# A change to a kernel

A Trainium2 kernel in raw Bass. Each change is traced through the code before it is run; then its result is given, and at the end why.

## The inputs

From the reference program:

~~~python
D_MODEL = 1024
BATCH = 1
SEQ = 512
DEPTH = 2
MLA_HEADS = 8
MLA_NOPE = 64
MLA_ROPE = 32
MLA_V = 64
Q_LORA = 384
KV_LORA = 256
MLA_WIDTH = MLA_HEADS * MLA_V
DIL_PAIRS = ((128, 1), (512, 4), (2048, 16))
DIL_GROUPS = 3
DIL_HEADS = 8
DIL_HD = 64
DIL_WIDTH = DIL_HEADS * DIL_HD
ROT_DIM = DIL_HD // 4
MIX_WIDTH = MLA_WIDTH + DIL_WIDTH
ROPE_THETA = 500000.0
Q_BLOCK = 128
EPS = 1e-6
IN_SPLITS = (Q_LORA, KV_LORA, MLA_ROPE, MLA_WIDTH, 3 * DIL_GROUPS * DIL_WIDTH, DIL_WIDTH)
IN_WIDTH = Q_LORA + KV_LORA + MLA_ROPE + MLA_WIDTH + 3 * DIL_GROUPS * DIL_WIDTH + DIL_WIDTH
GRID_W = 64
CTX_LEN = 256
N_Q_HEADS = 8
N_KV_HEADS = 2
HEAD_DIM = 64
Q_PER_KV = N_Q_HEADS // N_KV_HEADS
ATTN_WIDTH = N_Q_HEADS * HEAD_DIM
KV_WIDTH = N_KV_HEADS * HEAD_DIM
ROPE_THETA_2 = 10000.0
POOL_WINDOWS = (2, 4, 8, 16)
POOL_GROUP = 128
POOL_WIDTH = POOL_GROUP * len(POOL_WINDOWS)
SG_GROUPS = 4
SG_GROUP_WIDTH = 128
SG_CHUNK = 128
SG_WIDTH = SG_GROUPS * SG_GROUP_WIDTH
CONV_K = 3
def setup_inputs(seed=0):
    out = dict(first_inputs(seed))
    for name, value in second_inputs(seed + 1).items():
        if name != "x":
            out[name + "_2"] = value
    return out
def setup_inputs(seed=0):
    import zlib
    import numpy as np
    out = dict(_drawn_inputs(seed))
    spreads = {}
    factors = {'norm_g': 8.0,
     'q_norm_g': 8.0,
     'kv_norm_g': 8.0,
     'ctx_2': 5.451,
     'q_gain_2': 8.0,
     'k_gain_2': 8.0,
     'sg_gain_2': 4.651,
     'router_g_b_2': 20.897,
     'router_e_b_2': 22.484,
     'sg_b_2': 3.356}
    for name, (base, spread) in spreads.items():
        noise = np.random.default_rng([zlib.crc32(name.encode()), seed]).standard_normal(out[name].shape)
        drawn = base * np.exp(spread * noise) if base else spread * noise
        out[name] = __import__('jax').numpy.asarray(drawn.astype(out[name].dtype))
    for name, factor in factors.items():
        out[name] = (out[name] * factor).astype(out[name].dtype)
    return out
~~~

## The kernel

This version passes the check below. Parts that the changes do not touch are left out, as marked.

~~~python
import concourse.bass as bass
import numpy as np
from concourse import mybir
from contextlib import ExitStack
F32 = mybir.dt.float32
BF16 = mybir.dt.bfloat16
I32 = mybir.dt.int32
ALU = mybir.AluOpType
ACT = mybir.ActivationFunctionType
AX = mybir.AxisListType
ds = bass.ds
P = 128
S, D = 512, 1024
NT, KD = S // P, D // P
# ... lines 15 to 39 left out
def first_block(nc, d, keep, stack, sems):
    ident, prmT, gB, mT, ones, eps = (keep[n] for n in ("ident", "prmT", "gB", "mT", "ones", "eps"))
    psA, psT, psSO = (keep[n] for n in ("psA", "psT", "psSO"))
    psS, psO = psSO[:, 0:3, :].rearrange("p a n -> p (a n)"), psSO[:, 3, :]
    def sb(name, shape, dt=F32):
        return stack.enter_context(nc.sbuf_tensor(name, shape, dt))
    def sem(name):
        return sems.enter_context(nc.semaphore(name))
# ... lines 48 to 74 left out
    qtab = sb("qtab", [P, 2, S])
# ... lines 76 to 129 left out
    gb_copied = sem("gb_copied")
    mrow_ready = sem("mrow_ready")
# ... lines 132 to 138 stand in the diff
        return q < 2 * MODW // 512 and (q * 512 % MODW) // D in (2, 5)
    def rows(at):
        return slice(HD * at, HD * at + HD)
    def tile(t):
        return slice(t * P, (t + 1) * P)
# ... lines 144 to 159 left out
    def width(slot, n):
        return ring[:, slot, 0:KD * n].rearrange("p (k n) -> p k n", k=KD)
    def eighths(slot, at, n):
        return ring[:, slot, at:at + KD * n].rearrange("p (k n) -> p k n", k=KD)
    uq_v = ring[:, 0, 0:3 * 1024].rearrange("p (k n) -> p k n", k=3)
    ukv_v = [ring[:, slot, 3072:4096] for slot in (1, 2)]
# ... lines 166 to 168 left out
    QK_SLOT = (((1, 0, 1, 2), (2, 0, 2, 2), (1, 0, 1, 3)), ((2, 0, 2, 3), (1, 0, 1, 4), (2, 0, 2, 4)),
# ... lines 170 to 174 left out
    with nc.Block() as block:
        @block.sync
        def _(sp):
            def load(slot, src, n):
                sp.dma_start(ring[:, slot, 0:n], src).then_inc(w_loaded[slot], 16)
            def gate_cols(src):
                sp.dma_start(ring[:, 0, 3072:4096], src).then_inc(gw_loaded, 16)
            def queries_keys(L, hp, g):
                slot, at, loaded, _ = QK_SLOT[hp][g]
                sp.dma_start(ring[:, slot, at:at + 2048], d["w_qk"][L, hp, g]).then_inc(w_loaded[loaded], 16)
# ... lines 185 to 189 left out
            for L in range(DEPTH):
# ... lines 191 to 203 left out
                if L == 0:
                    sp.dma_start(ropeM[:], d["rope_m"]).then_inc(const_loaded, 16)
                    sp.dma_start(ropeD[:], d["rope_d"]).then_inc(const_loaded, 16)
                    sp.dma_start(qtab[:], d["q_tab"]).then_inc(const_loaded, 16)
# ... lines 208 to 264 left out
        def _(pool):
# ... lines 266 to 268 left out
            def multiply(b, row, loaded):
                pool.wait_ge(m_loaded[b], loaded)
                c_all = cs[:, row * KD:(row + 1) * KD].rearrange("p (k o) -> p k o", o=1)
                for k in range(KD):
                    nc.gpsimd.tensor_tensor(wm[:, b, k], wm[:, b, k], c_all[:, k].to_broadcast([P, MCH]), ALU.mult)
                pool.drain()
                for n in (4, 2):
                    for k in range(n):
                        nc.gpsimd.tensor_tensor(wm[:, b, k], wm[:, b, k], wm[:, b, n + k], ALU.add)
                    pool.drain()
                nc.gpsimd.tensor_tensor(macc[:, b], wm[:, b, 0], wm[:, b, 1], ALU.add)
                pool.drain()
            def pair(layer, col, out, row, n):
                for b in range(2):
                    pool.dma_start(wm[:, b], first(mod_v[layer, :, :, ds(col + b * MCH, MCH)]))\
                        .then_inc(m_loaded[b], 16)
                for b in range(2):
                    multiply(b, row, 16 * n + 16)
                    pool.dma_start(d["macc"][:, ds(out + b * MCH, MCH)], macc[:, b]).then_inc(m_stored, 16)
# ... lines 288 to 290 left out
            with pool.Fori(0, DEPTH) as l:
                with pool.Fori(0, pairs) as i:
                    pair(ds(l, 1), i * (2 * MCH), l * MODW + i * (2 * MCH), 0, l * pairs + i)
# ... lines 294 to 302 stand in the diff
            for b, n in enumerate((ROWS1, ROWS2)):
                nc.tensor.transpose(psT[:, b, 0:n], prm[0:n, b, :], ident[0:n, 0:n]).then_inc(prm_turned, 1)
# ... lines 305 to 335 left out
            def project_qk(L, hp, g, c):
                slot, at, loaded, count = QK_SLOT[hp][g]
                pe.wait_ge(w_loaded[loaded], 16 * (LOADS[loaded] * L + count))
                w = eighths(slot, at, 2 * P)
                columns(PA * L + pa_qk(hp, g, c), lambda k: w[:, k, tile(c)], hT, range(KD))
            def project_v(L, hp, t):
                slot, count = (0, 2 + hp) if hp else (2, 1)
                pe.wait_ge(w_loaded[slot], 16 * (LOADS[slot] * L + count))
                tokens(PA * L + pa_v(hp, t), t, width(slot, 384), 384)
# ... lines 345 to 417 left out
            def output(L, t, half, ks):
                n = PA * L + PA_OUT + 2 * t + half
                if ks[0] == 0:
                    if t == 0:
                        pe.wait_ge(w_loaded[OUT_SLOT[half]], 16 * LOADS[OUT_SLOT[half]] * (L + 1))
                    bank_free(n)
                for k in ks:
                    m = nc.tensor.matmul(psA[:, half, :], mixT[:, k, tile(t)], width(OUT_SLOT[half], 512)[:, k, :],
                                         start=(k == 0), stop=(k == KD - 1))
                if ks[-1] == KD - 1:
                    m.then_inc(pa_ready, 1)
# ... lines 429 to 547 left out
        def _(act):
# ... lines 549 to 661 left out
            for i in range(8):
                act.wait_ge(gb_ready, i + 1)
                nc.scalar.activation(gB[:, i, :], psA[:, i % 2, :], ACT.Copy).then_inc(gb_copied, 1)
        @block.vector
        def _(dve):
# ... lines 667 to 692 left out
            def hT_half(L, t):
# ... lines 694 to 696 left out
                nc.vector.tensor_tensor(hT[:, 4:KD, tile(t)], psT[:, 1, :].rearrange("p (k n) -> p k n", k=4),
                                        gain.to_broadcast([P, 4, P]), ALU.mult).then_inc(turned_copied[1], 1)
# ... lines 699 to 705 left out
            def rotated(hp, g, c):
# ... lines 707 to 710 left out
                nc.vector.tensor_tensor(out, out, swapped[:], ALU.add).then_inc(qk_roped, 1)
# ... lines 712 to 723 left out
            def gated_out(L, k, gate, n):
                dve.wait_ge(o_ready, 2 * (8 * L + k + 1))
                dve.wait_ge(*copied_of(PA * L + n))
                nc.vector.tensor_tensor(mixT[:, k, :], psO, gate, ALU.mult).then_inc(o_copied, 1)
# ... lines 728 to 736 left out
            for L in range(DEPTH):
# ... lines 738 to 790 left out
                for hp in range(4):
                    for t in range(NT):
                        m = 16 + 4 * hp + t
                        dve.wait_ge(s_ready, 2 * (STEPS * L + m) + 2)
                        for h in range(2):
# ... lines 796 to 799 left out
                            dve.sem_inc(negm_ready, 1)
                        if t == 0 and hp == 0:
                            gated_out(L, 3, gate_a[:, 1, :], PA_MLA[3] + 2)
                        elif t == 0:
                            dve.wait_ge(o_ready, 2 * (8 * L + 4 + hp))
                            nc.vector.tensor_copy(mixT[:, 3 + hp, :], psO).then_inc(o_copied, 1)
# ... lines 806 to 824 left out
                for t in range(NT):
                    for half in range(2):
# ... lines 827 to 829 left out
                        nc.vector.tensor_tensor(piece, piece, psA[:, half, :], ALU.add).then_inc(pa_copied[half], 1)
# ... lines 831 to 865 left out
EXPERTS, EG, D_EXP = 16, 4, 256
EXP_BUFS = 4
TOP = 2
CHUNKS = (TOP * S + EXPERTS * (P - 1)) // P
THR = CHUNKS + 1
def second_block(nc, d, keep, stack, sems):
    ident, prmT, gB, mT, ones, eps = (keep[n] for n in ("ident", "prmT", "gB", "mT", "ones", "eps"))
    psA, psT, psSO = (keep[n] for n in ("psA", "psT", "psSO"))
    psS, psO = psSO[:, 0:2, :], psSO[:, 2:4, :]
    def sb(name, shape, dt=F32):
        return stack.enter_context(nc.sbuf_tensor(name, shape, dt))
    def sem(name):
        return sems.enter_context(nc.semaphore(name))
    h = sb("h", [P, NT, D])
    aT = sb("aT", [P, KD, S])
    xm = sb("xm", [P, NT, D])
# ... lines 882 to 884 left out
    def part(at, *shape):
        n = 1
        for s in shape:
            n *= s
        v = arena[:, at:at + n]
        if len(shape) == 2:
            return v.rearrange("p (a b) -> p a b", a=shape[0])
        if len(shape) == 3:
            return v.rearrange("p (a b c) -> p a b c", a=shape[0], b=shape[1])
        return v
    flat_mix = mixT[:, :, :].rearrange("p k n -> p (k n)")
    cx = flat_mix[:, 0:CT * D].rearrange("p (t n) -> p t n", t=CT)
    cxn = flat_mix[:, CT * D:2 * CT * D].rearrange("p (t n) -> p t n", t=CT)
    flat_xm = xm[:, :, :].rearrange("p t n -> p (t n)")
    counts = flat_xm[:, 2048:4096].rearrange("p (g n) -> p g n", g=4)
    qk = part(0, NT, 640)
    prob2 = part(2560, 6, KEYS_2)
    probT2 = [part(7168, KEYS_2), part(7168 + KEYS_2, KEYS_2), flat_xm[:, 0:KEYS_2], flat_xm[:, KEYS_2:2 * KEYS_2]]
# ... lines 903 to 905 left out
    hcT = part(2560, KD, CTX)
    sq = part(5632, 2, 640)
    pbuf = part(9216, 4, PAD + S + PAD)
    sums = part(11328, 2, PAD + S + PAD)
    kc = part(12384, CT, P)
    vall = part(12640, CT + NT, P)
    u_tp, v_tp, s_tp = part(0, NT, 512), part(2048, NT, 512), part(4096, NT, 512)
    hx, bg = part(6144, 4, S), part(8192, 4, S)
# ... lines 914 to 920 stand in the diff
    thr, tokid = part(tab_at + 2 * P + 256, THR), part(tab_at + 2 * P + 256 + THR, TOP * NT)
    cno = part(tab_at + 2 * P + 264 + THR, THR)
    at = tab_at + 2 * P + 264 + 2 * THR
    own, further, eno = part(at, THR), part(at + THR, EXPERTS), part(at + THR + EXPERTS, EXPERTS)
    first4 = part(at + THR + 2 * EXPERTS, EG)
    TABW = 2 * P + 264 + 3 * THR + 2 * EXPERTS + EG
    tmp_at = tab_at + TABW
    sel = part(tmp_at, TOP, NT * EXPERTS)
    cnt = part(tmp_at + 192, NT + 1, EXPERTS)
    selsum = part(tmp_at + 400 + 16 * THR, NT + 1, EXPERTS)
    nch, incl, excl = part(tmp_at + 272, EXPERTS), part(tmp_at + 288, EXPERTS), part(tmp_at + 304, EXPERTS)
    slot, ge_sum = part(tmp_at + 320, TOP * NT), part(tmp_at + 328, TOP * NT)
    at_slot = part(tmp_at + 336, NT, EXPERTS)
    prio_hot = part(tmp_at + 320, NT, EG)
    past, chunk_hot = part(tmp_at + 400, TOP * NT, THR), part(tmp_at + 400 + 8 * THR, TOP * NT, CHUNKS)
    assert tmp_at + 400 + 16 * THR + (NT + 1) * EXPERTS <= 13408
    slot_hot = part(2048, TOP * NT, P)
    big = part(0, 1024)
# ... lines 939 to 942 left out
    down_w = [wslot(at, D, 2) for at in (4096, 10240, 12288, 14336)]
# ... lines 944 to 967 left out
    left = sb("left", [P, NT])
    prod = sb("prod", [P, NT, EG, EG])
# ... lines 970 to 976 stand in the diff
    cx_loaded = sem("cx_loaded")
    tab_loaded = sem("tab_loaded")
# ... lines 979 to 984 left out
    n_xn = sem("n_xn")
# ... lines 986 to 1015 left out
    def per_layer(name, n=0):
        if n:
            return [[sem(f"{name}{l}_{b}") for b in range(n)] for l in range(DEPTH)]
        return [sem(f"{name}{l}") for l in range(DEPTH)]
    exp_loaded = per_layer("exp_loaded", EXP_BUFS)
    idx_moved = per_layer("idx_moved")
    xg_loaded = per_layer("xg_loaded", 2)
    xt_ready = per_layer("xt_ready", 2)
    xt_done = per_layer("xt_done", 2)
    gu_ready = per_layer("gu_ready")
    sg_ready = per_layer("sg_ready")
    hid_ready = per_layer("hid_ready")
    ht_ready = per_layer("ht_ready")
# ... lines 1029 to 1043 stand in the diff
    N_CTX, N_MOE, N_ODD = 4, (6, 14), 10
    ODD_SLOT = (3, 0, 1, 2, 3)
    A_KV, A_CTX, A_POOL, A_PY, A_ODD, A_S = 4, 8, 10, 14, 18, 38
    def chunks(eng):
        return eng.value_load(plan[0:1, CHUNKS + 3:], min_val=EXPERTS, max_val=CHUNKS)
    def rows(ap):
        return ap.rearrange("a p k n -> p (a k) n")
    with nc.Block() as block:
        @block.sync
        def _(sp):
# ... lines 1054 to 1075 left out
            def load_experts(l, norm):
                sp.dma_start(part(tab_at, TABW), d["moe_tab"]).then_inc(mt_loaded, 16)
                for b in range(3):
                    load_expert(l, slice(b, b + 1), b)
                for t in range(NT):
                    sp.wait_ge(n_xn, norm + t + 1)
                    sp.dma_start(d["xs"][t * P:(t + 1) * P, :], xm[:, t, :]).then_inc(xs_stored, 16)
                sp.wait_ge(r_ready, NT * (l + 1))
                load_expert(l, slice(3, 4), 3)
                sp.wait_ge(plan_ready, l + 1)
                n = chunks(sp)
                with sp.Fori(0, (CHUNKS - 1) // EXP_BUFS) as i:
                    for b in range(EXP_BUFS):
                        c = EXP_BUFS * i + b
# ... lines 1090 to 1105 stand in the diff
                sp.wait_ge(a_ready, A_ODD + 4 * i + 4)
# ... lines 1107 to 1116 stand in the diff
            nc.gpsimd.memset(pbuf[:, :, PAD + S:], 0.0).then_inc(pad_ready, 1)
            pool.wait_ge(counts_loaded, 16)
            for g, w in enumerate(POOL_W):
                pool.wait_ge(a_copied, A_POOL + g + 1)
                src, n, m, b = pbuf[:, g, :], PAD + S + PAD, 1, 0
                while m < w:
                    n -= m
                    pool.drain()
                    nc.gpsimd.tensor_tensor(sums[:, b, 0:n], src[:, 0:n], src[:, m:m + n], ALU.add)
# ... lines 1126 to 1132 left out
            def experts(l):
                def gather(c, b):
                    nc.gpsimd.tensor_copy(idx1[:, b:b + 1], idx[:, ds(c, 1)]).then_inc(idx_moved[l], 1)
                    pool.wait_ge(idx_moved[l], c - 1)
# ... lines 1137 to 1162 stand in the diff
            nc.gpsimd.memset(zc[:, :, S + 1:], 0.0).then_inc(conv_in, 1)
            experts(1)
        @block.tensor
        def _(pe):
# ... lines 1167 to 1178 left out
            def tile(t):
                return slice(t * P, (t + 1) * P)
            def turn_norm(first, norm, between=lambda t: None):
                for t in range(NT):
                    pe.wait_ge(n_xn, norm + t + 1)
# ... lines 1184 to 1188 left out
            def turn_tile(first, norm, t):
                pe.wait_ge(n_xn, norm + t + 1)
                for half in range(2):
                    turn(first + 2 * t + half, [xm[:, t, tile(4 * half + k)] for k in range(4)])
            def route(l, t):
                pe.wait_ge(t_copied, T_N2[l] + 2 * t + 2)
                for k in range(KD):
                    m = nc.tensor.matmul(psO[:, 0, t * 20:t * 20 + 20], aT[:, k, tile(t)], rtw[:, l, k, :],
                                         start=(k == 0), stop=(k == KD - 1))
                m.then_inc(r_ready, 1)
            def out_product(l, halves):
                for w, wait in halves:
                    wait()
                for t in range(NT):
# ... lines 1203 to 1210 left out
                    if t >= 1:
                        turn_tile(T_N2[l], N_MOE[l], t - 1)
                    if t >= 2:
                        route(l, t - 2)
                turn_tile(T_N2[l], N_MOE[l], 3)
                route(l, 2)
                route(l, 3)
            def experts(l):
# ... lines 1219 to 1222 left out
                for s in range(NT + 1):
                    at = s * EXPERTS
                    m = nc.tensor.matmul(psO[:, 1, at:every], ones[:] if s else tri, flat_sum[:, 0:every - at],
                                         start=(s == 0), stop=(s == NT))
# ... lines 1227 to 1235 stand in the diff
                        if not first:
                            pe.wait_ge(xt_done[l][half], c)
# ... lines 1238 to 1248 left out
                def turn_hidden(c, b):
                    pe.wait_ge(hid_ready[l], c + 1)
                    for k in range(2):
                        m = nc.tensor.transpose(psS[:, b, tile(k)], hid[:, b, tile(k)], ident[:])
                    m.then_inc(ht_ready[l], 1)
                def down(c, b, w):
                    pe.wait_ge(ht_copied[l], c + 1)
                    for half in range(2):
                        pe.wait_ge(yc_copied[l], 2 * c + half + 1)
                        for k in range(2):
                            m = nc.tensor.matmul(psO[:, half, :], hidT[:, b, tile(k)],
# ... lines 1260 to 1267 left out
                with pe.Fori(0, (CHUNKS + 1) // EXP_BUFS) as i:
                    for w in range(EXP_BUFS):
                        c, b = EXP_BUFS * i + w, w % 2
                        then, use = (w + 1) % EXP_BUFS, i + 1 + (w + 1) // EXP_BUFS
                        with pe.If(c + 2 < n):
# ... lines 1273 to 1276 left out
                        with pe.Else():
                            with pe.If(c < n):
# ... lines 1279 to 1283 left out
                pe.sem_inc(moe_done, 1)
            turn_norm(0, 0)
            pe.wait_ge(n_xn, N_CTX + CT)
# ... lines 1287 to 1372 left out
            for c, slot in enumerate(ODD_SLOT):
                if c == 0:
                    continue
                pe.wait_ge(wodd_loaded[slot], 32 if c == 4 else 16)
# ... lines 1377 to 1401 left out
        def _(act):
# ... lines 1403 to 1405 left out
            def square_rows(tiles, ready=lambda i: None, base=0):
                for i, (src, junk) in enumerate(tiles):
# ... lines 1408 to 1411 left out
                    nc.scalar.activation(r, s, ACT.Sqrt, scale=1.0 / D, bias=eps[:]).then_inc(n_rms, 1)
# ... lines 1413 to 1422 left out
            def experts(l, mul, shift):
# ... lines 1424 to 1436 left out
                                                 scale=amul[:, mul, k:k + 1], bias=mT[:, shift + k:shift + k + 1])
                    m.then_inc(xt_done[l][0], 1)
# ... lines 1439 to 1448 stand in the diff
                rows_out(1, 1)
                silu(0, 0)
                with act.Fori(0, (CHUNKS + 1) // 2) as i:
                    for b in range(2):
                        c = 2 * i + b
                        with act.If(c < n):
                            with act.If(c + 2 < n):
# ... lines 1456 to 1462 stand in the diff
            for t in range(NT):
                copy_out(t, qk[:, t, 0:512], psA[:, t % 2, :])
# ... lines 1465 to 1496 left out
            def values_out(j):
                act.wait_ge(o2_ready, NT * j + NT)
                nc.scalar.activation(mixT[:, j, :], psO[:, j % 2, :], ACT.Copy).then_inc(o2_copied, 1)
# ... lines 1500 to 1513 left out
            for t in range(NT):
                square_residual(t, lambda: act.wait_ge(h_ready, t + 1))
# ... lines 1516 to 1542 left out
        def _(dve):
            def norm_tile(norm, i, src, out):
# ... lines 1545 to 1547 left out
                nc.vector.tensor_scalar(out, src, rs2[:, i:i + 1], None, ALU.mult).then_inc(n_xn, 1)
# ... lines 1549 to 1565 left out
            def modulated(first, out, width, mul, shift):
                for k in range(KD):
                    dve.wait_ge(t_ready, first + k + 1)
                    nc.vector.tensor_scalar(out[:, k, :], psT[:, (first + k) % 2, 0:width], amul[:, mul, k:k + 1],
                                            mT[:, shift + k:shift + k + 1], ALU.mult, ALU.add).then_inc(t_copied, 1)
# ... lines 1571 to 1575 left out
            def add_output(l, mul, shift, lows):
                for t in range(NT):
                    for half in range(2):
# ... lines 1579 to 1583 left out
                        nc.vector.tensor_tensor(piece, piece, tmp, ALU.add).then_inc(y2_added, 1)
# ... lines 1585 to 1595 left out
            def route(l):
# ... lines 1597 to 1633 left out
                nc.vector.tensor_tensor(flat_sum, sel[:, 0, :], sel[:, 1, :], ALU.add).then_inc(sel_ready, 1)
# ... lines 1635 to 1647 left out
                nc.vector.tensor_tensor(wts[:], wts[:], left[:].rearrange("p (o t) -> p o t", o=1).to_broadcast([P, TOP, NT]),
                                        ALU.mult)
                dve.wait_ge(cnt_ready, l + 1)
                nc.vector.tensor_copy(cnt.rearrange("p t e -> p (t e)"), psO[:, 1, 0:(NT + 1) * EXPERTS])
# ... lines 1652 to 1654 left out
                nc.vector.tensor_tensor(out, last.rearrange("p (e o) -> p e o", o=1).to_broadcast([P, EXPERTS, NT - 1]),
                                        thr[:, 1:NT].rearrange("p (o j) -> p o j", o=1).to_broadcast([P, EXPERTS, NT - 1]), ALU.is_gt)
                dve.drain()
                nc.vector.tensor_reduce(nch, out, AX.X, ALU.add)
                dve.drain()
                out = big[:, 0:EXPERTS * EXPERTS].rearrange("p (e j) -> p e j", e=EXPERTS)
                nc.vector.tensor_tensor(out, low16, nch.rearrange("p (o j) -> p o j", o=1).to_broadcast([P, EXPERTS, EXPERTS]), ALU.mult)
                dve.drain()
                nc.vector.tensor_reduce(incl, out, AX.X, ALU.add)
                dve.drain()
                out = big[:, 0:THR * EXPERTS].rearrange("p (c e) -> p c e", c=THR)
                nc.vector.tensor_tensor(out, cno.rearrange("p (c o) -> p c o", o=1).to_broadcast([P, THR, EXPERTS]),
                                        incl.rearrange("p (o e) -> p o e", o=1).to_broadcast([P, THR, EXPERTS]), ALU.is_ge)
                nc.vector.tensor_scalar(plan[:, CHUNKS + 3:], incl[:, EXPERTS - 1:EXPERTS], float(EXPERTS), None, ALU.add)
                nc.vector.tensor_tensor(excl, incl, nch, ALU.subtract)
                dve.drain()
                nc.vector.tensor_reduce(past[:, 0, :], out, AX.X, ALU.add)
                nc.vector.tensor_tensor(excl, excl, further, ALU.add)
                dve.drain()
                nc.vector.tensor_tensor(plan[:, 0:THR], past[:, 0, :], own, ALU.add)
                nc.vector.scalar_tensor_tensor(at_slot, cnt[:, 0:NT, :], float(P),
                                               excl.rearrange("p (o e) -> p o e", o=1).to_broadcast([P, NT, EXPERTS]),
                                               ALU.is_ge, ALU.mult)
                dve.drain()
                nc.vector.scalar_tensor_tensor(at_slot, at_slot, float(P), cnt[:, 0:NT, :], ALU.mult, ALU.add)
                dve.drain()
                nc.vector.tensor_tensor(at_slot, at_slot, eno.rearrange("p (o e) -> p o e", o=1).to_broadcast([P, NT, EXPERTS]), ALU.add)
                dve.drain()
                out = big[:, 0:TOP * NT * EXPERTS]
                for i in range(TOP):
                    nc.vector.tensor_tensor(out[:, i * 64:(i + 1) * 64], sel[:, i, :], at_slot.rearrange("p t e -> p (t e)"), ALU.mult)
                dve.drain()
                nc.vector.tensor_reduce(slot, out.rearrange("p (s e) -> p s e", e=EXPERTS), AX.X, ALU.add)
                dve.drain()
                def each(x, n):
                    return x.rearrange("p (s o) -> p s o", o=1).to_broadcast([P, TOP * NT, n])
# ... lines 1691 to 1709 stand in the diff
                    dve.wait_ge(xt_ready[l][1], c + 1)
                    for k in range(4, KD):
                        m = nc.vector.tensor_scalar(xgT[:, b, k, :], psT[:, 1, (k - 4) * P:(k - 3) * P], amul[:, mul, k:k + 1],
                                                    mT[:, shift + k:shift + k + 1], ALU.mult, ALU.add)
# ... lines 1714 to 1716 left out
                    nc.vector.tensor_tensor(hid[:, b, :], sg[:, b, :], psA[:, b, D_EXP:], ALU.mult).then_inc(hid_ready[l], 1)
                def hidden_out(c, b):
# ... lines 1719 to 1729 stand in the diff
                rows_out(1, 1)
                times_up(0, 0)
                with dve.Fori(0, (CHUNKS + 1) // 2) as i:
                    for b in range(2):
                        c = 2 * i + b
                        with dve.If(c < n):
                            with dve.If(c + 2 < n):
                                rows_out(c + 2, b)
                            hidden_out(c, b)
# ... lines 1739 to 1752 stand in the diff
            for t in range(NT):
                norm_residual(0, t)
# ... lines 1755 to 1761 left out
            for t in range(NT):
                dve.wait_ge(sq_ready, t + 1)
                nc.vector.tensor_reduce(ssh[:, 10 * t:10 * t + 10], heads(sq[:, t % 2, :], 10), AX.X, ALU.add).then_inc(sq_used, 1)
            dve.wait_ge(sq_ready, 5)
            nc.vector.tensor_reduce(ssh[:, 40:44], heads(sq[:, 0, 0:CT * P], 4), AX.X, ALU.add).then_inc(sq_used, 1)
# ... lines 1767 to 1771 left out
            def across(x, n):
                return x.rearrange("p (o n) -> p o n", o=1).to_broadcast([P, n, HD])
            def down(x, n):
                return x.rearrange("p (h o) -> p h o", o=1).to_broadcast([P, n, HD])
# ... lines 1776 to 1784 left out
            for t in range(NT):
                x = heads(qk[:, t, :], 10)
                nc.vector.tensor_tensor(heads(sq[:, 0, :], 10), x, across(rope2[:, 0, t, :], 10), ALU.mult)
                for c in range(2):
# ... lines 1789 to 1793 left out
                    nc.vector.tensor_tensor(out, other, sin.to_broadcast([P, 10, 2, 16]), ALU.mult)
                dve.drain()
                m = nc.vector.tensor_tensor(x, heads(sq[:, 0, :], 10), heads(sq[:, 1, :], 10), ALU.add)
                dve.drain()
            dve.sem_inc(qk_ready, 1)
# ... lines 1799 to 1804 left out
            def maximum(u):
# ... lines 1806 to 1808 left out
                src = (psS, psA)[u % 2][:, :, :].rearrange("p a n -> p (a n)")[:, 0:KEYS_2]
                nc.vector.tensor_tensor_reduce(prob2[:, u % 6, :], src, zeros2, 1.0, 3e38, ALU.add, ALU.min,
                                               negm2[:, u % 6:u % 6 + 1])
                dve.drain()
                dve.sem_inc(negm2_ready, 1)
# ... lines 1814 to 1835 left out
                    maximum(2 * m + 4)
                    maximum(2 * m + 5)
# ... lines 1838 to 1844 stand in the diff
                    norm_residual(N_ODD, t - 1)
            modulated_high(T_ODD, 2, 3, 48, NT)
# ... lines 1847 to 1856 left out
            for t in range(NT):
                v4 = v_tp[:, t, :].rearrange("p (g n) -> p g n", g=4)
                r4 = rsh[:, 4 * t:4 * t + 4].rearrange("p (g o) -> p g o", o=1).to_broadcast([P, 4, P])
# ... lines 1860 to 1869 left out
            for i in (1, 2):
                dve.drain()
                for g in range(4):
                    nc.vector.scalar_tensor_tensor(hx[:, g, :], zc[:, g, i:i + S], tap(i, g), hx[:, g, :], ALU.mult, ALU.add)
# ... lines 1874 to 1878 left out
                nc.vector.tensor_tensor(u_tp[:, t, :], u_tp[:, t, :], s_tp[:, t, :], ALU.mult).then_inc(yc_ready, 1)
            for k in range(4):
# ... lines 1881 to 1888 stand in the diff
    pos = (16 * np.arange(32)[None, None, :] + 4 * np.arange(4)[None, :, None] + np.arange(4)[:, None, None]).reshape(4, 128)
    def rope(positions, dim, theta):
        inv = (1.0 / (np.float32(theta) ** (np.arange(0, dim, 2, dtype=np.float32) / np.float32(dim)))).astype(np.float32)
        ang = positions[..., None].astype(np.float32) * inv
        return np.cos(ang).astype(np.float32), np.sin(ang).astype(np.float32)
    def tables(positions, dim, theta):
        c, s = rope(positions, dim, theta)
        both = np.stack([np.concatenate([c, c], -1), np.concatenate([-s, s], -1)])
        return np.ascontiguousarray(both.transpose(2, 0, 1, 3))
    grid = np.arange(512).reshape(4, 128)
# ... lines 1899 to 1905 left out
    t = np.arange(512)
# ... lines 1907 to 1919 left out
    rows128, thr = np.arange(128), 24
    both = lambda a: np.broadcast_to(a, (128, a.shape[-1]))
# ... lines 1922 to 1928 stand in the diff
    out["router_b"] = np.concatenate([f["router_g_b_2"], f["router_e_b_2"]], -1)
    for n in ("ctx", "even_w_in", "even_w_out", "odd_w_in", "odd_w_out", "pool_w", "sg_w"):
        out[n] = f[n + "_2"][0]
    paired = np.arange(512).reshape(2, 4, 64).transpose(1, 0, 2).reshape(-1)
# ... lines 1933 to 1940 left out
    flat_rows = lambda a, lead: a.reshape(a.shape[:lead] + (P, -1))
# ... lines 1942 to 1967 left out
def program(nc, d, out):
    d = dict(d, out=out)
# ... lines 1970 to 1976 stand in the diff
        keep = {
            "ident": sb("ident", [P, P]),
            "prmT": sb("prmT", [P, 2, P]),
            "gB": sb("gB", [P, 8, 512]),
# ... lines 1981 to 1984 left out
        for name, banks in (("psA", 2), ("psT", 2), ("psSO", 4)):
            keep[name] = both.enter_context(nc.psum_tensor(name, [P, banks, 512], F32))
        keep["waited"] = both.enter_context(nc.semaphore("waited"))
        with ExitStack() as stack:
            first_block(nc, d, keep, stack, both)
        with ExitStack() as stack:
            second_block(nc, d, keep, stack, both)
def kernel(**inputs):
# ... lines 1993 to 1996 left out
    for name, a in layouts(inputs).items():
        arrays[f"in_{name}"] = a
        d[name] = nc.dram_tensor(f"in_{name}", a.shape, mybir.dt.from_np(a.dtype), kind="ExternalInput").ap()
    out = nc.dram_tensor("out_dram", (S, D), F32, kind="ExternalOutput").ap()
    program(nc, d, out)
    r = run_bass_kernel_spmd(nc, [arrays], core_ids=[0])
    return r.results[0]["out_dram"].reshape(1, S, D)
~~~

## The check

Each version is built for the chip and then run in the instruction-level simulator with its race detector on. The run must end, and the outputs must be finite and agree with the reference within bounds. A version can fail by a data race, a semaphore race, a deadlock, NaN or inf, wrong values, a read of memory that it has not written, or a refusal by the build. The simulator fills memory that was never written with NaN and refuses most reads of bytes that still belong to an earlier tile.

## Change 1, to the kernel above

~~~diff
--- before.py
+++ after.py
@@ -132,7 +132,6 @@
     mrow_used = sem("mrow_used")
     xf_ready = sem("xf_ready")
     x_stored = sem("x_stored")
-    ys_filled = sem("ys_filled")
     MPIECE = MACC // 4
     MROWS = MPIECE // 512
     def is_gate(q):
@@ -294,9 +293,6 @@
             with pool.Fori(0, 2 * D // (2 * MCH)) as i:
                 pair(slice(0, 1), i * (2 * MCH), 2 * MODW + i * (2 * MCH), 1, DEPTH * pairs + i)
             pool.wait_ge(const_loaded, 48)
-            ys = d["ys"].rearrange("(c p) n -> p c n", p=P)
-            pool.dma_start(ys, qtab[:].rearrange("p (o h) n -> p o (h n)", o=1).to_broadcast(list(ys.shape))).then_inc(ys_filled, 16)
-            pool.wait_ge(ys_filled, 16)
         @block.tensor
         def _(pe):
             pe.wait_ge(prm_loaded, 48)
@@ -914,7 +910,6 @@
     zc = part(10240, 4, S + 2)
     sgw, sggain = part(12296, 4, P), part(12808, 512)
     xg, xgT, ysb = part(0, 2, D), part(2048, 2, KD, P), part(4096, 2, D)
-    ygat = part(0, TOP, NT, D)
     sg, hid, hidT = part(8192, 2, D_EXP), part(8704, 2, D_EXP), part(9216, 2, D_EXP)
     tab_at = 9728
     tri, low16, iota = part(tab_at, P), part(tab_at + P, EXPERTS, EXPERTS), part(tab_at + P + 256, P)
@@ -970,7 +965,10 @@
     wts = sb("wts", [P, TOP, NT])
     idx = sb("idx", [P, CHUNKS + 3], I32)
     idx1 = sb("idx1", [P, 2], I32)
-    slots = sb("slots", [P, TOP * NT], I32)
+    home = sb("home", [P, CHUNKS + 3], I32)
+    home1 = sb("home1", [P, 2], I32)
+    wslots = sb("wslots", [P, CHUNKS + 3])
+    wslot1 = sb("wslot1", [P, 2])
     plan = sb("plan", [P, CHUNKS + 4], I32)
     waited = keep["waited"]
     h_loaded = [sem(f"h_loaded{i}") for i in range(2)]
@@ -1029,15 +1027,17 @@
     ht_copied = per_layer("ht_copied")
     yc_half = per_layer("yc_half", 2)
     yc_copied = per_layer("yc_copied")
-    y_stored = per_layer("y_stored")
-    yg_loaded = [sem(f"yg_loaded{t}") for t in range(NT)]
+    summed = per_layer("summed")
+    home_ready = sem("home_ready")
+    wt_ready = sem("wt_ready")
+    home_moved = per_layer("home_moved")
+    h_back = [sem(f"h_back{t}") for t in range(NT)]
     h_ready = sem("h_ready")
     v_rms = sem("v_rms")
     v_ready = sem("v_ready")
     yc_ready = sem("yc_ready")
     conv_in = sem("conv_in")
     yd_ready = sem("yd_ready")
-    stored = sem("stored")
     T_CTX, T_K, T_Q, T_ATT, T_N2 = 8, 16, 18, 22, (86, 108)
     T_ODD, T_SG, T_YC = 94, 102, 104
     PAIRS = NT * Q_HEADS // 2
@@ -1090,16 +1090,18 @@
                         with sp.If(c + EXP_BUFS < n):
                             e = sp.value_load(plan[0:1, ds(c + EXP_BUFS, 1)], min_val=0, max_val=EXPERTS - 1)
                             load_expert(l, ds(e, 1), b, c + 1)
+                return n
             sp.wait_ge(y2_ready, 8)
             sp.dma_start(sgw, d["sg_w"].rearrange("g p q -> p g q")).then_inc(sgw_loaded, 16)
             sp.dma_start(sggain, d["sg_gain"].partition_broadcast(P)).then_inc(sgw_loaded, 16)
             w_i = d["odd_w_in"].rearrange("(k p) n -> p k n", p=P)
             w_o = d["odd_w_out"].rearrange("(k p) n -> p k n", p=P)
-            load_experts(0, N_MOE[0])
+            n = load_experts(0, N_MOE[0])
             sp.wait_ge(moe_done, 1)
             sp.dma_start(wslot(4096 * ODD_SLOT[0]), w_i[:, :, 0:512]).then_inc(wodd_loaded[ODD_SLOT[0]], 16)
-            for t in range(NT):
-                sp.wait_ge(yg_loaded[t], 32)
+            sp.wait_ge(summed[0], 16 * n + 64)
+            for t in range(NT):
+                sp.dma_start(h[:, t, :], d["sum"][0][t * P:(t + 1) * P, :]).then_inc(h_back[t], 16)
             for c in range(1, 4):
                 sp.dma_start(wslot(4096 * ODD_SLOT[c]), w_i[:, :, 512 * c:512 * c + 512]).then_inc(wodd_loaded[ODD_SLOT[c]], 16)
             for i, (slot, chunk) in enumerate(((3, w_i[:, :, 2048:2560]), (0, w_o[:, :, 0:512]), (1, w_o[:, :, 512:1024]))):
@@ -1107,10 +1109,6 @@
                 sp.dma_start(wslot(4096 * slot), chunk).then_inc(wodd_loaded[slot], 16)
             sp.wait_ge(y2_ready, 16)
             load_experts(1, N_MOE[1])
-            for t in range(NT):
-                sp.wait_ge(h_ready, NT + t + 1)
-                sp.dma_start(d["out"][t * P:(t + 1) * P, :], h[:, t, :]).then_inc(stored, 16)
-            sp.wait_ge(stored, 16 * NT)
         @block.gpsimd
         def _(pool):
             nc.gpsimd.memset(pbuf[:, :, 0:PAD], 0.0)
@@ -1137,26 +1135,40 @@
                     pool.sem_inc(waited, 1)
                     pool.indirect_dma_start(xg[:, b, :], None, d["xs"], bass.IndirectOffsetOnAxis(idx1[:, b:b + 1], 0))\
                         .then_inc(xg_loaded[l][b], 16)
+                def move(c, b):
+                    nc.gpsimd.tensor_copy(home1[:, b:b + 1], home[:, ds(c, 1)])
+                    nc.gpsimd.tensor_copy(wslot1[:, b:b + 1], wslots[:, ds(c, 1)]).then_inc(home_moved[l], 1)
+                for t in range(NT):
+                    pool.wait_ge(n_xn, N_MOE[l] + t + 1)
+                    pool.dma_start(d["sum"][l][t * P:(t + 1) * P, :], h[:, t, :]).then_inc(summed[l], 16)
                 pool.wait_ge(plan_ready, l + 1)
                 pool.wait_ge(xs_stored, 16 * NT * (l + 1))
                 n = chunks(pool)
                 for b in range(2):
                     pool.indirect_dma_start(xg[:, b, :], None, d["xs"], bass.IndirectOffsetOnAxis(idx[:, b:b + 1], 0))\
                         .then_inc(xg_loaded[l][b], 16)
+                for x in (idx, home, wslots):
+                    nc.gpsimd.memset(x[:, CHUNKS:], 0)
+                pool.wait_ge(home_ready, l + 1)
+                move(0, 0)
                 with pool.Fori(0, (CHUNKS + 1) // 2) as i:
                     for b in range(2):
                         c = 2 * i + b
-                        with pool.If(c + 2 < n):
+                        with pool.If(c < n):
                             pool.wait_ge(xt_ready[l][1], c + 1)
                             pool.sem_inc(waited, 1)
                             gather(c + 2, b)
-                pool.wait_ge(y_stored[l], 16 * n + 16)
+                            move(c + 1, 1 - b)
+                            pool.wait_ge(xg_loaded[l][b], 16 * i + 32)
+                            pool.wait_ge(yc_copied[l], 2 * c + 4)
+                            pool.wait_ge(home_moved[l], c + 1)
+                            pool.wait_ge(summed[l], 16 * c + 64)
+                            pool.sem_inc(waited, 1)
+                            pool.indirect_dma_start(d["sum"][l], bass.IndirectOffsetOnAxis(home1[:, b:b + 1], 0), ysb[:, b, :], None,
+                                                    bounds_check=S - 1, oob_is_err=False, compute_op=ALU.add)\
+                                .then_inc(summed[l], 16)
+                pool.wait_ge(summed[l], 16 * n + 64)
                 pool.sem_inc(waited, 1)
-                for t in range(NT):
-                    for i in range(TOP):
-                        s = NT * i + t
-                        pool.indirect_dma_start(ygat[:, i, t, :], None, d["ys"],
-                                                bass.IndirectOffsetOnAxis(slots[:, s:s + 1], 0)).then_inc(yg_loaded[t], 16)
             experts(0)
             pool.wait_ge(h_ready, NT)
             nc.gpsimd.memset(zc[:, :, 0:1], 0.0)
@@ -1227,9 +1239,14 @@
                 m.then_inc(cnt_ready, 1)
                 pe.wait_ge(hot_ready, l + 1)
                 for s in range(TOP * NT):
-                    m = nc.tensor.matmul(psS[:, 0, 0:CHUNKS], slot_hot[:, s, :], chunk_hot[:, s, :],
+                    m = nc.tensor.matmul(psS[:, 0, 0:CHUNKS], slot_hot[:, s, :], past[:, s, 0:CHUNKS],
                                          start=(s == 0), stop=(s == TOP * NT - 1))
                 m.then_inc(idx_ready, 1)
+                pe.wait_ge(wt_ready, 2 * l + 1)
+                for s in range(TOP * NT):
+                    m = nc.tensor.matmul(psS[:, 1, 0:CHUNKS], slot_hot[:, s, :], chunk_hot[:, s, :],
+                                         start=(s == 0), stop=(s == TOP * NT - 1))
+                m.then_inc(wt_ready, 1)
                 def turn_rows(c, b, use, first=False):
                     pe.wait_ge(xg_loaded[l][b], 16 * use)
                     for half in range(2):
@@ -1439,10 +1456,6 @@
                 def silu(c, b):
                     act.wait_ge(gu_ready[l], c + 1)
                     nc.scalar.activation(sg[:, b, :], psA[:, b, 0:D_EXP], ACT.Silu).then_inc(sg_ready[l], 1)
-                def output(c, b):
-                    act.wait_ge(yc_copied[l], 2 * c + 4)
-                    act.dma_start(d["ys"][ds(c * P, P), :], ysb[:, b, :]).then_inc(y_stored[l], 16)
-                act.sem_inc(y_stored[l], 16)
                 act.wait_ge(plan_ready, l + 1)
                 n = chunks(act)
                 rows_out(0, 0)
@@ -1456,7 +1469,6 @@
                                 rows_out(c + 2, b)
                             with act.If(c + 1 < n):
                                 silu(c + 1, 1 - b)
-                            output(c, b)
             square_rows(residual_tiles(), lambda t: act.wait_ge(h_loaded[t // 2], 32))
             act.wait_ge(cx_loaded, 16)
             square_rows([(cx[:, t, :], cxn[:, t, :]) for t in range(CT)], base=NT)
@@ -1691,19 +1703,23 @@
                 def along(x, n):
                     return x.rearrange("p (o n) -> p o n", o=1).to_broadcast([P, TOP * NT, n])
                 nc.vector.tensor_tensor(past, each(slot, THR), along(thr, THR), ALU.is_ge)
-                nc.vector.tensor_copy(slots[:], slot)
                 dve.drain()
                 nc.vector.tensor_reduce(ge_sum, past, AX.X, ALU.add)
                 nc.vector.tensor_tensor(chunk_hot, past[:, :, 0:CHUNKS], past[:, :, 1:], ALU.subtract)
                 dve.drain()
-                nc.vector.tensor_tensor(chunk_hot, chunk_hot, each(tokid, CHUNKS), ALU.mult)
+                nc.vector.tensor_tensor(past[:, :, 0:CHUNKS], chunk_hot, each(tokid, CHUNKS), ALU.mult)
                 nc.vector.scalar_tensor_tensor(slot, ge_sum, -float(P), slot, ALU.mult, ALU.add)
                 dve.drain()
                 nc.vector.tensor_tensor(slot_hot, along(iota, P), each(slot, P), ALU.is_equal).then_inc(hot_ready, 1)
+                nc.vector.tensor_tensor(chunk_hot, chunk_hot, each(wts[:].rearrange("p i t -> p (i t)"), CHUNKS),
+                                        ALU.mult).then_inc(wt_ready, 1)
                 dve.wait_ge(idx_ready, l + 1)
-                nc.vector.tensor_copy(idx[:, 0:CHUNKS], psS[:, 0, 0:CHUNKS])
+                nc.vector.tensor_scalar(idx[:, 0:CHUNKS], psS[:, 0, 0:CHUNKS], float(S), float(S - 1), ALU.add, ALU.min)
                 dve.drain()
                 dve.sem_inc(plan_ready, 1)
+                nc.vector.tensor_scalar(home[:, 0:CHUNKS], psS[:, 0, 0:CHUNKS], float(S), None, ALU.add)
+                dve.wait_ge(wt_ready, 2 * l + 2)
+                nc.vector.tensor_copy(wslots[:, 0:CHUNKS], psS[:, 1, 0:CHUNKS]).then_inc(home_ready, 1)
             def experts(l, mul, shift):
                 route(l)
                 def rows_out(c, b):
@@ -1719,11 +1735,12 @@
                     dve.wait_ge(ht_ready[l], c + 1)
                     nc.vector.tensor_copy(hidT[:, b, :], psS[:, b, 0:D_EXP]).then_inc(ht_copied[l], 1)
                 def output(c, b):
-                    dve.wait_ge(y_stored[l], 16 * c + 16)
+                    dve.wait_ge(summed[l], 16 * c + 48)
+                    dve.wait_ge(home_moved[l], c + 1)
                     for half in range(2):
                         dve.wait_ge(yc_half[l][half], c + 1)
-                        nc.vector.tensor_tensor(ysb[:, b, half * 512:half * 512 + 512], psO[:, half, :],
-                                                gB[:, 4 * l + 2 + half, :], ALU.mult).then_inc(yc_copied[l], 1)
+                        nc.vector.scalar_tensor_tensor(ysb[:, b, half * 512:half * 512 + 512], psO[:, half, :], wslot1[:, b:b + 1],
+                                                       gB[:, 4 * l + 2 + half, :], ALU.mult, ALU.mult).then_inc(yc_copied[l], 1)
                 dve.sem_inc(yc_copied[l], 2)
                 n = chunks(dve)
                 rows_out(0, 0)
@@ -1739,14 +1756,9 @@
                             with dve.If(c + 1 < n):
                                 times_up(c + 1, 1 - b)
                             output(c, b)
-            def combine(l, t):
-                dve.wait_ge(yg_loaded[t], 32 * (l + 1))
-                for i in range(TOP):
-                    m = nc.vector.scalar_tensor_tensor(h[:, t, :], ygat[:, i, t, :], wts[:, i, t:t + 1], h[:, t, :],
-                                                       ALU.mult, ALU.add)
-                    if i == 0:
-                        dve.drain()
-                m.then_inc(h_ready, 1)
+            def returned(t):
+                dve.wait_ge(h_back[t], 16)
+                dve.sem_inc(h_ready, 1)
             for i, (scale, gain) in enumerate(((8, C_N1), (104, C_N1), (32, C_N2), (56, C_N1 + KD), (80, C_N2 + KD))):
                 nc.vector.scalar_tensor_tensor(amul[:, i, :], mT[:, scale:scale + KD], 1.0, prmT[:, 0, gain:gain + KD],
                                                ALU.add, ALU.mult)
@@ -1838,7 +1850,7 @@
             add_output(0, 2, 24, 0)
             experts(0, 2, 24)
             for t in range(NT):
-                combine(0, t)
+                returned(t)
                 if t >= 2:
                     modulated_high(T_ODD, t - 2, 3, 48, NT)
                 if t >= 1:
@@ -1881,8 +1893,6 @@
                 copy_turned(T_YC + k, mixT[:, k, :], psT[:, k % 2, :])
             add_output(1, 4, 72, 2 * NT)
             experts(1, 4, 72)
-            for t in range(NT):
-                combine(1, t)
 def layouts(inputs):
     f = {k: np.ascontiguousarray(v) for k, v in inputs.items()}
     rows = lambda *names: np.concatenate([f[n].reshape(-1, 128) for n in names])
@@ -1922,7 +1932,7 @@
     out["moe_tab"] = np.concatenate([
         rows128[:, None] < rows128[None, :],
         both(np.tri(16).reshape(1, 256)), both(rows128[None] - 128), both(128 * np.arange(thr)[None]),
-        np.tile(rows128[:, None] + 128 * np.arange(4)[None], (1, 2)), both(np.arange(thr)[None] - 16),
+        np.tile(rows128[:, None] + 128 * np.arange(4)[None] - 512, (1, 2)), both(np.arange(thr)[None] - 16),
         both(np.where(np.arange(thr) < 16, np.arange(thr), 0)[None]), both(15 - np.arange(16)[None]),
         both(128 * np.arange(16)[None]), both(np.arange(4, 0, -1)[None])], -1).astype(np.float32)
     out["router_w"] = np.concatenate([f["router_g_w_2"], f["router_e_w_2"]], -1)
@@ -1970,7 +1980,7 @@
     d["x1"] = nc.dram_tensor("x1_scratch", (S, D), F32, kind="Internal").ap()
     d["macc"] = nc.dram_tensor("macc_scratch", (P, MACC), F32, kind="Internal").ap()
     d["xs"] = nc.dram_tensor("xs_scratch", (S, D), F32, kind="Internal").ap()
-    d["ys"] = nc.dram_tensor("ys_scratch", (THR * P, D), F32, kind="Internal").ap()
+    d["sum"] = [nc.dram_tensor("sum_scratch", (S, D), F32, kind="Internal").ap(), out]
     with ExitStack() as both:
         def sb(name, shape):
             return both.enter_context(nc.sbuf_tensor(name, shape, F32))
~~~

### Trace

1. The diff, in order.
 - First block: `ys_filled` and the fill of `ys` go; the wait `const_loaded, 48` stays.
 - `ygat` and `slots` go; `home`, `home1`, `wslots`, `wslot1` come.
 - Semaphores: `y_stored`, `yg_loaded`, `stored` go; `summed`, `home_ready`, `wt_ready`, `home_moved`, `h_back` come.
 - SP: `load_experts` returns `n`; SP waits on `summed[0]` and reloads `h`; the stores to `out` go.
 - Pool: stores `h` into `sum[l]`, adds `move`, and scatters `ysb` with an add.
 - PE: `past` replaces `chunk_hot` in the first product; a second product goes to `psS[:, 1]`.
 - ACT: `output` goes.
 - DVE: builds `idx`, `home`, `wslots`; its `output` multiplies by `wslot1`; `combine` becomes `returned`.
 - `moe_tab`: token ids are lowered by 512. `sum[1]` is `out`.

2. Indices. `tokid` now holds token − 512. An occupied slot sums to token − 512, an empty one to 0. `home` adds S = 512: token for an occupied slot, 512 for an empty one. `bounds_check=S - 1, oob_is_err=False` drops 512. `idx` takes the minimum with 511, so an empty slot gathers row 511, which exists. A chunk belongs to one expert, and a token's two choices are different experts, so destinations within one scatter are unique. That meets the Trainium skill's DMA warning about repeated indices in an accumulating scatter.

3. Weight product. Does `past` get overwritten too early? `ge_sum` and `chunk_hot` read it, then `dve.drain()`, then it takes the token product. After another drain, `chunk_hot` is scaled by the weights while PE reads `past` and `slot_hot`, not `chunk_hot`. PE waits `wt_ready, 2 * l + 1`, DVE waits `2 * l + 2`; layer 0 runs 1 (DVE) and 2 (PE), layer 1 runs 3 and 4, each increment ordered behind the previous one. Order s = 4i + t agrees between `slot`, `(i t)` and `tokid`. `psS[:, 1]` is a closed group of its own in bank 1. The copy to `wslots` precedes the DVE work that later gives `hid_ready`, so `turn_hidden` cannot overwrite it early. Closed.

4. Operands and sizes. CHUNKS = (1024 + 2032) // 128 = 23, and n lies in 16..23. `gather(c + 2)` reaches index n + 1, at most 24 of 26 columns; `move(c + 1)` reaches n, at most 23. Columns from 23 up are zeroed by the three memsets. In `scalar_tensor_tensor` only `psO` is in PSUM, with `wslot1` a [P, 1] scalar. An accumulating DMA must come from GpSimd, as the Trainium skill says on its DMA page, and it does.

5. Can the loop deadlock? DVE first adds 2 to `yc_copied`, then 2 per chunk, so output c brings it to 2c + 4, the value Pool awaits. Trip c = 0: `move(0, 0)` has made `home_moved` 1; output 0 can go; Pool issues gather 2 and move 1, sees `xg_loaded[0]` at 32, `yc_copied` at 4, `summed` at 64, and scatters. Trip c = 10: i = 5, `xg_loaded[0]` 112 is met by seven gathers into slot 0; `summed` 224 needs scatters 0..9. Last trip c = n − 1: `xt_ready` n is met by the last real chunk, and the surplus gathers are waited for. The final value 16n + 64 equals 4 stores plus n scatters. No cycle.

6. `ysb[:, b]` reuse. Output c waits `summed[l], 16 * c + 48`. For c = 2 that is 80, the completion of scatter 0; for c = 10 it is 208, scatter 8. The right reader each time. At c = 0 it is 48 while four stores raise the semaphore to 64. No earlier reader of `ysb` needs it, so data are unharmed.

7. `h` and `out`. Pool stores `h` tile t after `n_xn` passes its norm. SP waits for 16n + 64 before reloading `h`, so the stores' reads are finished. `h_back[t]` precedes `h_ready`. In layer 1 the stores into `out` complete before scatter 0 (64), and Pool waits for the last scatter. Each scatter waits for all earlier ones, so read-modify-writes of shared rows do not overlap. Closed by `pool.wait_ge(summed[l], 16 * c + 64)`.

8. `wslot1` reuse. Trip c writes column 1 − b for chunk c + 1. The previous reader is DVE's output c − 1; trip c − 1 waited `yc_copied` 2c + 2, which covers it. Closed.

9. `home1` reuse. Who last read column 1 − b? Scatter c − 1, whose offsets are `home1[:, 1 - b:2 - b]` seen from trip c. Is that scatter complete when `move(c + 1, 1 - b)` writes? Trip 0: move 1 writes column 1; scatter 0 reads column 0 and is issued last. Trip 1: Pool waits `xt_ready[1]` ≥ 2, issues gather 3, then `move(2, 0)` runs `tensor_copy(home1[:, 0:1], home[:, 2])`. The wait for scatter 0, `summed` ≥ 80, stands only after this. Does `xt_ready` 2 imply it? PE turning chunk 1 depends on gather 1 and `xt_done`, not on a scatter. `idx_moved` concerns only `idx1`. Output 1 needs `summed` 64, which scatter 0 does not supply.

10. Does program order on Pool close it? The Trainium skill's GPSIMD page says descriptors are generated by a pair of Q7 cores, and that consecutive Pool instructions are not a barrier between Q7 cores: a core starts the next instruction when its own share is done. The copy of partitions 32..127 is done by other cores than 0 and 1. So issue order does not make the offset read finish before the overwrite. `idx1` has a stronger chain: its column is rewritten only after `xt_ready` has shown the old gather landed. `home1` lacks one; the same pattern recurs at c = 10 (`move(11, 1)` against scatter 9) and at the last trip.

11. Remaining places. ACT loses only waits tied to its own store. The surplus gathers land before the arena is reused. With `ys` gone, every row of `sum` is written by the four stores before an add reads it.

12. Ranking. Arithmetic, counts and completion hold. The weightiest fault is the unordered write of `home1` against the preceding scatter's offsets, present on every trip from c = 1. A checker that takes the offsets as read at issue on Pool would let that go, and whether it does is not shown, so the forecast is a data race, held with moderate confidence.

Verdict before the run: it fails with a data race (chance of passing: 46 in 100).

### Result

The version failed with a data race.

~~~text
RaceCondition: Single-core race (core 0)
WRITE(home1) without proper synchronization with prior op READ(home1) that updates summed0 to 80, but this WRITE only waited on summed0 >= 64.
Prior Instruction I-7238 :  PL DMACopy out=[dt.float32@sum_scratch_set:[[1024, 512], [1, 1024]]] in=[dt.float32@arena_set+4096:[[13408, 128], [1, 1024]], dt.int32@home1_set:[[2, 128], [1, 1]], R[Pool_val_511_7236]] queue=qPoolDynamic mode=Copy oob_is_err=False cce_op=AluOpType.add single_packet=False ant_dge_precooked=False  update:S[summed0]+=16
Current Instruction I-7261 :  PL TensorCopy out=[dt.int32@home1_set:[[2, 128], [1, 1]]] in=[dt.int32@home_set:R[Pool_tmp_7264][[26, 128], [1, 1]]] 
~~~

## Trying a fix

Step 9 found it: the WRITE is `move(2, 0)` in trip 1, the READ is scatter 0's offsets, and that write needs `summed0` at 80, not 64. The wait must precede `move`. Step 6's 48 is raised to 64 too.

~~~diff
--- before.py
+++ after.py
@@ -1159,9 +1159,9 @@
                             pool.sem_inc(waited, 1)
                             gather(c + 2, b)
+                            pool.wait_ge(summed[l], 16 * c + 64)
                             move(c + 1, 1 - b)
                             pool.wait_ge(xg_loaded[l][b], 16 * i + 32)
                             pool.wait_ge(yc_copied[l], 2 * c + 4)
                             pool.wait_ge(home_moved[l], c + 1)
-                            pool.wait_ge(summed[l], 16 * c + 64)
                             pool.sem_inc(waited, 1)
                             pool.indirect_dma_start(d["sum"][l], bass.IndirectOffsetOnAxis(home1[:, b:b + 1], 0), ysb[:, b, :], None,
@@ -1736,5 +1736,5 @@
                     nc.vector.tensor_copy(hidT[:, b, :], psS[:, b, 0:D_EXP]).then_inc(ht_copied[l], 1)
                 def output(c, b):
-                    dve.wait_ge(summed[l], 16 * c + 48)
+                    dve.wait_ge(summed[l], 16 * c + 64)
                     dve.wait_ge(home_moved[l], c + 1)
                     for half in range(2):
~~~

In trip c the count 16c + 64 includes scatter c - 1, the last reader of the column that `move(c + 1, 1 - b)` writes, and the scatter still follows the same wait. Output c now also waits for scatter c - 1, which needs only output c - 1, so no cycle arises. All four stores are counted at c = 0. The remaining risk is a second fault later in the run, in layer 1 or the reload of `h`, that this early stop hid. Chance of passing: 74 in 100.

The patched version passed the check.

The pass confirms that the moved wait orders the `home1` write after the scatter, which cures the race; the patched version was not run on a chip. The second hunk adds more order than needed: `ysb` halves alternate, yet output c waits for scatter c − 1, so that overlap goes. No run tested that hunk alone. "needs only output c - 1" is false: that scatter also waits on `xg_loaded`, `home_moved` and earlier scatters.

## Why change 1 failed

The rule comes from the message: an indirect DMA counts as reading its offset operand until its completion semaphore has risen. Before the change, the gathers into `ygat` each had their own column of `slots`, and no column was rewritten among them.

Harm on a chip is unclear: before `move`, `gather` waits on `idx_moved` for its own copy, whose completion needs all eight cores, so the cores that generate the scatter's descriptors have passed it by then. The run does not show whether all of its offsets have been read at that point.

The trace in hindsight. The forecast was right, and step 9 decided it with the very pair of instructions that the checker named. Recounted, the sums in steps 4 to 9 hold.

Step 9's "`idx_moved` concerns only `idx1`" holds for what the semaphore counts. But trip 1 waits for 2, its own copy, which stands after scatter 0 on Pool, so all eight cores have finished that copy before `move`. Step 10 leaves this out when it argues from the cores; the checker's objection does not need that argument.

The result settles step 12's doubt: the checker does not treat offsets as read at issue. The failing run had already passed step 6's wait for 48 in output 0 of layer 0, since trip 0 awaits `yc_copied` at 4, and the checker stopped at another place. The patched version replaces that wait, so its pass says nothing of the old count.

To carry over. When an offset buffer that feeds an indirect DMA is rewritten, check that the write is ordered after the completion of the DMA that last used those bytes; here the right wait existed but stood below the write.
